# A change to a kernel

A Trainium2 kernel in raw Bass. Each change is traced through the code before it is run; then its result is given, and at the end why.

## The inputs

From the reference program:

~~~python
D_MODEL = 1024
BATCH = 1
SEQ = 1024
DEPTH = 2
CHUNK = 64
N_MIXERS = 2
N_SB_LAYERS = (DEPTH + 1) // 2
N_CV_LAYERS = DEPTH // 2
SB_HEADS = 16
SB_HEAD_DIM = D_MODEL // SB_HEADS
Q_BLOCK = 128
CONV_WIDTH = 31
N_EXPERTS = 16
N_GROUPS = 4
EXPERTS_PER_GROUP = N_EXPERTS // N_GROUPS
TOP_K = 2
D_EXPERT = 512
EXPERT_BLOCK = 256
NORM_EPS = 1e-6
kernel_name = "hybrid_stickbreak_conformer_groupmoe"
_drawn_inputs = setup_inputs
def setup_inputs(seed: int = 0) -> dict:
    key = jax.random.key(seed)
    ks = jax.random.split(key, 24)
    D, F, E = D_MODEL, D_EXPERT, N_EXPERTS
    nrm = lambda k, shape, s: jax.random.normal(k, shape, jnp.float32) * s
    return {
        "x": nrm(ks[0], (BATCH, SEQ, D), 1.0),
        "c": nrm(ks[1], (BATCH, D), 1.0),
        "norm1_g": 1.0 + nrm(ks[2], (DEPTH, D), 0.02),
        "norm2_g": 1.0 + nrm(ks[3], (DEPTH, D), 0.02),
        "w_ada": nrm(ks[4], (DEPTH, D, 6 * D), 0.5 * D ** -0.5),
        "b_ada": nrm(ks[5], (DEPTH, 6 * D), 0.02),
        "sb_w_qkv": nrm(ks[6], (N_SB_LAYERS, D, 3 * D), D ** -0.5),
        "sb_w_o": nrm(ks[7], (N_SB_LAYERS, D, D), D ** -0.5),
        "cv_w_in": nrm(ks[8], (N_CV_LAYERS, D, 2 * D), D ** -0.5),
        "cv_b_in": nrm(ks[9], (N_CV_LAYERS, 2 * D), 0.02),
        "cv_w_dw": nrm(ks[10], (N_CV_LAYERS, CONV_WIDTH, D), CONV_WIDTH ** -0.5),
        "cv_b_dw": nrm(ks[11], (N_CV_LAYERS, D), 0.02),
        "cv_ln_g": 1.0 + nrm(ks[12], (N_CV_LAYERS, D), 0.02),
        "cv_ln_b": nrm(ks[13], (N_CV_LAYERS, D), 0.02),
        "cv_w_out": nrm(ks[14], (N_CV_LAYERS, D, D), D ** -0.5),
        "cv_b_out": nrm(ks[15], (N_CV_LAYERS, D), 0.02),
        "w_router": nrm(ks[16], (D, E), D ** -0.5),
        "b_router": nrm(ks[17], (E,), 0.01),
        "moe_w_gate": nrm(ks[18], (DEPTH, E, D, F), D ** -0.5),
        "moe_w_up": nrm(ks[19], (DEPTH, E, D, F), D ** -0.5),
        "moe_w_down": nrm(ks[20], (DEPTH, E, F, D), F ** -0.5),
        "final_g": 1.0 + nrm(ks[21], (D,), 0.02),
    }
def setup_inputs(seed=0):
    import zlib
    import numpy as np
    out = dict(_drawn_inputs(seed))
    spreads = {}
    factors = {'cv_b_in': 4.233,
     'cv_b_dw': 3.283,
     'cv_ln_g': 3.633,
     'cv_ln_b': 4.353,
     'cv_b_out': 3.555,
     'final_g': 2.75}
    for name, (base, spread) in spreads.items():
        noise = np.random.default_rng([zlib.crc32(name.encode()), seed]).standard_normal(out[name].shape)
        drawn = base * np.exp(spread * noise) if base else spread * noise
        out[name] = __import__('jax').numpy.asarray(drawn.astype(out[name].dtype))
    for name, factor in factors.items():
        out[name] = (out[name] * factor).astype(out[name].dtype)
    return out
~~~

## The kernel

This version passes the check below. Parts that the changes do not touch are left out, as marked.

~~~python
from contextlib import ExitStack
import concourse.bass as bass
from concourse import mybir
P = 128
T, D, F, E = 1024, 1024, 512, 16
HEADS, HD = 16, 64
TT, DC = T // P, D // P
GROUPS, EPG = 4, 4
CW = 31
EPS = 1e-6
PIECE = DC * 512
ADA = 12
FIRST_ADA = 4
# ... lines 14 to 21 left out
PARTS = 4
# ... lines 23 to 25 left out
WIDTH = (P * FIRST, T - P * FIRST)
# ... lines 27 to 37 left out
def trunk(nc, x, c_col, b_ada, final_g, vec_cols, b_out, b_router, w_router, w_ada, w_qkv, w_o, w_in, w_out,
# ... lines 39 to 43 left out
    h_dram = [nc.dram_tensor(f"h_rows{l}", (T, D), f32, kind="Internal").ap() for l in range(2)]
    y_dram = [nc.dram_tensor(f"expert_rows{l}", (MAXBLK * UNIT, D), f32, kind="Internal").ap() for l in range(2)]
    ctx = ExitStack()
    with ctx:
        def sb(name, shape, dt=f32):
            return ctx.enter_context(nc.sbuf_tensor(name, shape, dt))
        def sem(name):
            return ctx.enter_context(nc.semaphore(name))
        xq = sb("xq", [P, TT, DC, P])
        kv = sb("kv", [P, 4 * PIECE])
        hT = sb("hT", [P, DC, T])
        ring = sb("ring", [P, 3, PIECE])
# ... lines 56 to 64 left out
        modc = sb("modc", [P, 6, 2, DC])
# ... lines 66 to 88 left out
        vslot = [kv[:, (2 + u) * PIECE:(3 + u) * PIECE] for u in range(2)]
        bias = oT[:, :, :].rearrange("p c t -> p (c t)").rearrange("p (u n) -> p u n", u=2)
        ada_first = [ring[:, 2, :], ring[:, 0, :], ring[:, 1, :], vslot[0]]
# ... lines 92 to 94 left out
        kT = kv[:, 0:2 * PIECE].rearrange("p (c t) -> p c t", c=DC)
        vt = kv[:, 2 * PIECE:4 * PIECE].rearrange("p (s f) -> p s f", s=TT)
        beta, omega, prob = hT[:, 0:2, :], hT[:, 2:4, :], hT[:, 4:6, :]
        probT = [hT[:, 6:8, :], ring[:, 2, D:3 * D].rearrange("p (u t) -> p u t", u=2)]
        oTs = [oT[:, :, :], bcA[:, :].rearrange("p (c t) -> p c t", c=DC)]
        UW = T + CW - 1
        u_all = kv[:, 0:DC * UW].rearrange("p (c t) -> p c t", c=DC)
        o_ = DC * UW
        xt = [kv[:, o_:o_ + FIRST * D].rearrange("p (t d) -> p t d", t=FIRST),
              ring[:, 1, 0:TILES[1] * D].rearrange("p (t d) -> p t d", t=TILES[1])]
        b_gated = ring[:, 1, 3 * D:4 * D]
# ... lines 106 to 116 left out
        hflat = hT[:, :, :].rearrange("p c t -> p (c t)")
# ... lines 118 to 123 left out
        spare = kv[:, 3 * PIECE:4 * PIECE]
        wset = [[ring[:, 0, :], ring[:, 1, :]], [kv[:, 0:PIECE], kv[:, PIECE:2 * PIECE]],
                [hflat[:, DC * P * 4:DC * P * 8], spare]]
        wdown = [[ring[:, 2, D * f:D * (f + 1)] for f in range(QUARTERS)],
                 [kv[:, 2 * PIECE + D * f:2 * PIECE + D * (f + 1)] for f in range(QUARTERS)],
# ... lines 129 to 137 left out
            spare[:, n * P:n * P + E * (TT + 1)].rearrange("p (e t) -> p e t", t=TT + 1) for n in (24, 26, 28))
        ps = ctx.enter_context(nc.psum_tensor("ps", [P, 8 * 512], f32))
        def bank(b, n=1):
            return ps[:, 512 * b:512 * (b + n)]
        const_made, quarters_made = sem("const_made"), sem("quarters_made")
        x_loaded, cols_loaded = [sem(f"x_loaded{h}") for h in range(2)], sem("cols_loaded")
# ... lines 144 to 149 stand in the diff
        bias_zeroed, ada_step, ada_summed, ada_reduced, row_kept = (
            sem("bias_zeroed"), sem("ada_step"), sem("ada_summed"), sem("ada_reduced"), sem("row_kept"))
        bc_loaded, gate_loaded, modc_loaded, modc_made = (sem("bc_loaded"), sem("gate_loaded"), sem("modc_loaded"),
                                                          sem("modc_made"))
        root_done = sem("root_done")
        sq_done, h_made, h_turned, h_kept, h_kept2 = (sem("sq_done"), sem("h_made"), sem("h_turned"), sem("h_kept"),
                                                      sem("h_kept2"))
        h_stored = [sem(f"h_stored{b}") for b in range(4)]
        at_loaded = [sem(f"at_loaded{k}") for k in range(3)]
        proj_done, proj_kept = sem("proj_done"), sem("proj_kept")
        z_done, sig_done, omega_done, scanned = sem("z_done"), sem("sig_done"), sem("omega_done"), sem("scanned")
        prob_made, prob_turned, probT_kept, av_done = (sem("prob_made"), sem("prob_turned"), sem("probT_kept"),
                                                       sem("av_done"))
        oT_kept, wo_done, wo_scaled, x_again, x_made = (sem("oT_kept"), sem("wo_done"), sem("wo_scaled"),
                                                        sem("x_again"), sem("x_made"))
        cv_loaded = [sem(f"cv_loaded{k}") for k in range(3)]
        values_done, gates_done, usig_done, u_done, conv_done = (
            sem("values_done"), sem("gates_done"), sem("usig_done"), sem("u_done"), sem("conv_done"))
        conv_turned, conv_kept, diag_made, taps_summed, taps_kept = (
            sem("conv_turned"), sem("conv_kept"), sem("diag_made"), sem("taps_summed"), sem("taps_kept"))
        ln_root, ln_scaled, bn_made, normed, turned_back, ln_done = (
            sem("ln_root"), sem("ln_scaled"), sem("bn_made"), sem("normed"), sem("turned_back"),
            sem("ln_done"))
        x_biased, shift_loaded = sem("x_biased"), [sem(f"shift_loaded{u}") for u in range(2)]
        out_done, out_kept, out_read, out_used = sem("out_done"), sem("out_kept"), sem("out_read"), sem("out_used")
        both = lambda name: [sem(f"{name}{l}") for l in range(2)]
# ... lines 176 to 178 left out
        bounds_made, table_summed, table_made = both("bounds_made"), both("table_summed"), both("table_made")
        w_loaded = [[sem(f"w_loaded{s}{k}") for k in range(3)] for s in range(3)]
        warmed, idx_made, idx_next = sem("warmed"), both("idx_made"), both("idx_next")
        x_gathered = [[sem(f"x_gathered{l}{u}") for u in range(2)] for l in range(2)]
        x_turned, x_scaled, xT_kept = both("x_turned"), both("x_scaled"), both("xT_kept")
# ... lines 184 to 190 stand in the diff
        final_made, out_stored = sem("final_made"), [sem(f"out_stored{b}") for b in range(2)]
        block = ctx.enter_context(nc.Block())
        MOD = [(0, 0, 1, 2), (0, 3, 4, 5), (1, 0, 1, 2), (1, 3, 4, 5), (0, 3, 4, 5), (1, 3, 4, 5)]
        def set_of(e):
            return e % 3 if e < E - 1 else 1
        def pieces_before(l, e):
            return l * sum(set_of(o) == set_of(e) for o in range(E)) + sum(set_of(o) == set_of(e) for o in range(e))
        def qk_bank(n):
            return 0 if n % 2 else 6
# ... lines 200 to 209 left out
        def turn_bank(n, t):
            return (2, 4, 2, 4, 2, 0, 2, 0)[t] if n == 3 else (0, 2, 0, 2, 4, 2, 4, 2)[t] if n == 0 else 0 if (n, t) == (2, TT - 1) else 2 * (t % 2)
        def turned_there(n, t):
            return max([k for k in range(t) if turn_bank(n, k) == turn_bank(n, t)], default=-1)
# ... lines 214 to 236 left out
        def reduced_after(cc):
            return sum(cc >= after for after in GROUP_AFTER)
# ... lines 239 to 248 left out
        def _(sp):
            sp.dma_start(cols[:, :], vec_cols).then_inc(cols_loaded, 16)
            sp.dma_start(wr[:, :, :], w_router).then_inc(cols_loaded, 16)
            sp.dma_start(brt[:, :], b_router.partition_broadcast(P)).then_inc(cols_loaded, 16)
            def load_x(h):
                tiles = slice(TT // 2 * h, TT // 2 * (h + 1))
                sp.dma_start(xq[:, tiles, :, :].rearrange("p t c j -> p t (c j)"),
# ... lines 256 to 271 stand in the diff
                if 2 <= j <= 4:
                    with sp.Fori(*((1, 4), (4, 7), (7, REST_ADA // 2))[j - 2]) as i:
                        for u in range(2):
                            sp.wait_ge(ada_summed, 2 * i + u - 1)
                            sp.dma_start(vslot[u], w_ada[ds(2 * i + u + FIRST_ADA, 1)].rearrange("a p n -> (a p) n")
                                         ).then_inc(ada_loaded[u], 16)
            for l in range(2):
                sp.wait_ge(stored[l], 16)
            def part(ap, q):
                return ap[:, PIECE // PARTS * q:PIECE // PARTS * (q + 1)]
            def load_gate_up(s, k, src):
                for q in range(PARTS):
# ... lines 284 to 320 left out
            sp.wait_ge(h_turned, 2 * TT)
# ... lines 322 to 340 left out
            for j in range(10):
# ... lines 342 to 351 left out
                for q in range(PARTS):
                    sp.dma_start(part(ring[:, j % 3, :], q), part(src, q)).then_inc(cv_loaded[j % 3], 16)
# ... lines 354 to 373 left out
        def _(pool):
# ... lines 375 to 403 left out
            def load_modc(n):
                l, shift, scale, gate = MOD[n]
                with nc.allow_non_contiguous_dma("a vector by its chunks, to columns"):
                    for k, j in enumerate((shift, scale)):
                        if n >= 4:
                            for q in range(QUARTERS):
                                pool.dma_start(modc[UNIT * q:UNIT * (q + 1), n, k, :],
                                               mod_quarter(l, j, q)).then_inc(modc_loaded, 16)
                        else:
                            pool.dma_start(modc[:, n, k, :], mod_col(l, j)).then_inc(modc_loaded, 16)
# ... lines 414 to 424 left out
            def store_rows(g):
                pool.wait_ge(row_kept, g + 1)
                for k in range(4):
                    m = FIRST_ADA + 4 * g + k
                    pool.dma_start(mod_dram[512 * m:512 * (m + 1)].unsqueeze(0), ada_out[32 * k:32 * k + 1, g % 2, :]
                                   ).then_inc(row_stored[g % 2], 16)
            for n in range(REST_ADA):
                if n >= 2:
                    pool.wait_ge(ada_summed, n - 1)
                pool.dma_start(bias[0:1, n % 2, :], b_ada[:, 512 * (FIRST_ADA + n):512 * (FIRST_ADA + n + 1)]
# ... lines 435 to 443 left out
            for qb in range(TT):
# ... lines 445 to 447 left out
                if qb in (3, 4):
                    if qb == 3:
                        pool.wait_ge(zeros_made, 1)
                    pool.dma_start(y_dram[qb - 3][MINBLK * E * UNIT:, :].rearrange("(b p) d -> p b d", p=P),
                                   ring[:, 2, 0:D].unsqueeze(1).to_broadcast([P, (MAXBLK - MINBLK * E) * UNIT // P, D])).then_inc(
                                       stored[qb - 3], 16)
            def moe(l):
# ... lines 455 to 481 left out
                pool.wait_ge(rows_stored[l], 1)
                for t in range(TT):
                    if t >= 4:
                        pool.wait_ge(x_added[l], t - 3)
                    for k in range(2):
# ... lines 487 to 493 stand in the diff
            pool.wait_ge(x_made, 2 * TT)
            store_h(1, TT - 1)
            load_gate_quarters(0, 5)
            moe(0)
            load_gate(1, 2)
            def make_taps(n):
                c = SUMMED[n][1]
                shape = [P, QUARTERS * TAP_SETS, 32]
                nc.gpsimd.tensor_tensor(tap_set.rearrange("p (s m) -> p s m", m=32),
                                        fold.unsqueeze(1).to_broadcast(shape),
                                        w_tap[:, 32 * c:32 * c + 32].unsqueeze(2).to_broadcast(shape),
                                        ALU.mult).then_inc(diag_made, 1)
# ... lines 506 to 520 left out
        def _(act):
# ... lines 522 to 525 left out
            def square(n, t):
                if n == 1:
                    spare_row = ring[:, 2, 3 * D:4 * D] if t < TT - 1 else bcB[:, :]
# ... lines 529 to 536 left out
            def norm_keep(n, t):
                act.wait_ge(h_turned, TT * n + t + 1)
                for c in range(4):
                    ins = nc.scalar.activation(hT[:, c, t * P:(t + 1) * P],
                                               bank(turn_bank(n, t))[:, c * P:(c + 1) * P], ACT.Identity,
                                               bias=modc[:, n, 0, c:c + 1], scale=modc[:, n, 1, c:c + 1])
                ins.then_inc(h_kept, 1)
# ... lines 544 to 546 left out
            def keep_rows(g):
                if g >= 2:
                    act.wait_ge(row_stored[g % 2], 64 * (g // 2))
                act.wait_ge(ada_reduced, g + 1)
                nc.scalar.activation(ada_out[:, g % 2, :], bank(4 + g % 2), ACT.Copy).then_inc(row_kept, 1)
            act.wait_ge(const_made, 2)
            for h in range(2):
                act.wait_ge(x_loaded[h], 16)
# ... lines 555 to 563 stand in the diff
                    keep_rows(kept)
                    kept += 1
                act.wait_ge(proj_done, cc + 1)
                src = bank(qk_bank(cc), 2)
                if cc < 8:
                    nc.scalar.activation(xq[:, :, cc, :], src.rearrange("p (t j) -> p t j", t=TT),
                                         ACT.Copy).then_inc(proj_kept, 1)
                else:
                    nc.scalar.activation(kT[:, cc - 8, :], src, ACT.Copy).then_inc(proj_kept, 1)
# ... lines 573 to 576 left out
            for t in range(TT):
                act.wait_ge(proj_done, 16 + 2 * (t + 1))
                nc.scalar.activation(vt[:, t, :], bank(qk_bank(t), 2), ACT.Copy).then_inc(proj_kept, 1)
# ... lines 580 to 592 left out
            def keep_turned(p, u):
# ... lines 594 to 597 left out
                for k in range(turn_chunks(qb)):
# ... lines 599 to 601 left out
                    nc.scalar.activation(probT[p % 2][:, u, n0:n1], bank(4 + n % 2)[:, 0:n1 - n0],
                                         ACT.Copy).then_inc(probT_kept, 1)
            def keep_outputs(group):
# ... lines 605 to 608 left out
                nc.scalar.activation(oTs[qb % 2][:, 4 * half:4 * half + 4, :],
                                     bank(6).rearrange("p (c t) -> p c t", c=4), ACT.Copy).then_inc(oT_kept, 1)
# ... lines 611 to 629 left out
            def moe(l):
# ... lines 631 to 654 left out
                nc.scalar.activation(ss[:, 0:1], eps[:, :], ACT.Copy).then_inc(rows_stored[l], 1)
# ... lines 656 to 658 left out
            act.wait_ge(modc_made, 4)
            for t in range(TT):
                norm_keep(1, t)
# ... lines 662 to 671 left out
            for t in range(TT + 2):
# ... lines 673 to 676 left out
                if t >= 2:
                    norm_keep(2, t - 2)
                if t == FIRST + 1:
                    gate(0)
            def keep_chunk(n):
                h, c = TURNED[n]
                act.wait_ge(conv_turned, n + 1)
                nc.scalar.activation(xt[h][:, :, c * P:(c + 1) * P],
                                     bank(0, 2)[:, 0:WIDTH[h]].rearrange("p (t j) -> p t j", j=P),
                                     ACT.Copy).then_inc(conv_kept, 1)
# ... lines 687 to 706 left out
            def keep_out(n):
                act.wait_ge(out_done, n + 1)
                nc.scalar.activation(xt[0][:, n // 2, 512 * (n % 2):512 * (n % 2) + 512], out_bank(n // 2, n % 2),
                                     ACT.Copy).then_inc(out_kept, 1)
            act.wait_ge(h_turned, 3 * TT)
# ... lines 712 to 771 left out
            norm_keep(3, 0)
            late_square(5)
            roots(3, 5)
            norm_keep(3, 1)
            norm_keep(3, 2)
            late_square(6)
            roots(3, 6)
            norm_keep(3, 3)
            norm_keep(3, 4)
            late_square(7)
            roots(3, 7)
            norm_keep(3, 5)
            keep_scores(1, 0)
            norm_keep(3, 6)
            norm_keep(3, 7)
# ... lines 787 to 792 left out
        def _(dve):
# ... lines 794 to 804 left out
            def norm_scale(n, t):
                dve.wait_ge(root_done, TT * n + t + 1)
                step(V.reciprocal(rstd[:, t:t + 1], rstd[:, t:t + 1]))
                if n == 4:
                    if t >= 2:
                        dve.wait_ge(out_stored[t % 2], 16 * (t // 2))
                    V.scalar_tensor_tensor(hbuf[t % 2], xtile(t), rstd[:, t:t + 1], bcA[:, :], ALU.mult,
                                           ALU.mult).then_inc(final_made, 1)
                    return
                if t >= 4 and n != 1:
                    dve.wait_ge(h_turned, TT * n + t - 3)
                    if n == 3:
                        dve.wait_ge(h_stored[t % 4], 16 * (TT // 4 + t // 4))
                V.tensor_scalar(hrow(n, t), xtile(t), rstd[:, t:t + 1], None, ALU.mult).then_inc(h_made, 1)
            def norm_keep(n, t):
                dve.wait_ge(h_turned, TT * n + t + 1)
                for c in range(4, DC):
                    ins = V.tensor_scalar(hT[:, c, t * P:(t + 1) * P], bank(turn_bank(n, t) + 1)[:, (c - 4) * P:(c - 3) * P],
                                          modc[:, n, 1, c:c + 1], modc[:, n, 0, c:c + 1], ALU.mult, ALU.add)
                ins.then_inc(h_kept2, 1)
            def make_modc(n):
                gain = norm_c[:, DC * n:DC * (n + 1)] if n < 4 else norm_quarters[:, DC * (n - 4):DC * (n - 3)]
                V.scalar_tensor_tensor(modc[:, n, 1, :], modc[:, n, 1, :], 1.0, gain,
                                       ALU.add, ALU.mult).then_inc(modc_made, 1)
            for t in range(4):
# ... lines 830 to 845 stand in the diff
                norm_keep(0, t)
            V.memset(oT[:, :, :], 0.0).then_inc(bias_zeroed, 1)
            dve.wait_ge(h_turned, TT)
            def sum_pieces(g, first=False):
                if not first:
# ... lines 851 to 857 stand in the diff
                            dve.wait_ge(ada_step, 28 * g + 7 * k + c)
                        ins = V.scalar_tensor_tensor(ada_sum[k], vslot[u][:, 512 * c:512 * c + 512],
                                                     cond[:, c:c + 1], ada_sum[k] if c else bias[:, u, :],
                                                     ALU.mult, ALU.add)
                        ins.then_inc(ada_step if c < DC - 1 else ada_summed, 1)
            sum_pieces(0, first=True)
            with dve.Fori(1, ADA_GROUPS) as g:
                sum_pieces(g)
            def probabilities(p, u):
                w, g = (p // DC + 1) * P, 2 * p + u
                dve.wait_ge(omega_done, g + 1)
                V.tensor_tensor_scan(pbuf[:, u, D - w:D][:, ::-1], omega[:, u, 0:w][:, ::-1], omega[:, u, 0:w], 1.0,
                                     ALU.mult, ALU.bypass).then_inc(scanned, 1)
# ... lines 871 to 874 left out
                V.tensor_tensor(prob[:, u, 0:w], beta[:, u, 0:w], pbuf[:, u, D - w + 1:D + 1],
                                ALU.mult).then_inc(prob_made, 1)
            def add_projection(qb, half):
                n, cs = 2 * qb + half, slice(512 * half, 512 * half + 512)
# ... lines 879 to 882 left out
                V.tensor_tensor(xt, wo_bank(qb, half), bcC[:, cs], ALU.mult).then_inc(wo_scaled, 1)
                dve.wait_ge(wo_scaled, n + 1)
                V.tensor_tensor(xt, xt, bcB[:, cs], ALU.add).then_inc(x_made, 1)
            dve.wait_ge(proj_done, 32)
            V.memset(ring[:, 2, 0:D], 0.0).then_inc(zeros_made, 1)
# ... lines 888 to 902 left out
            def moe(l):
# ... lines 904 to 927 left out
                biased = mark(V.tensor_tensor(sel, score, brt[:, :].unsqueeze(1).to_broadcast([P, TT, E]), ALU.add))
# ... lines 929 to 936 left out
                step(V.tensor_reduce(grouped(rank), beats, AX.X, ALU.add))
                step(V.scalar_tensor_tensor(grouped(best), grouped(rank), 2.0, s4, ALU.is_lt, ALU.mult))
                step(V.tensor_reduce(gs.rearrange("p t g -> p (t g)"), grouped(best), AX.X, ALU.add))
                step(V.tensor_reduce(top, gs, AX.X, ALU.max))
                step(V.tensor_tensor(same, gs, top.to_broadcast([P, TT, GROUPS]), ALU.is_equal))
                step(V.tensor_tensor(same, same, pref_g[:, :, :], ALU.mult))
# ... lines 943 to 946 left out
                both_picked = mark(V.scalar_tensor_tensor(
                    route_both[:, :, 1:].rearrange("p (g j) t -> p t g j", j=EPG), rank.rearrange(by_group, j=EPG), 2.0,
                    group.unsqueeze(3).to_broadcast([P, TT, GROUPS, EPG]), ALU.is_lt, ALU.mult))
                for k in range(2):
                    V.scalar_tensor_tensor(grouped(chosen[:, k, :, :]), grouped(rank), float(k), in_group, ALU.is_equal,
                                           ALU.mult)
                after(both_picked)
                flat = [ap.rearrange("p e t -> p (e t)") for ap in (route_run, reset, route_both)]
                V.tensor_tensor_scan(flat[0], flat[1], flat[2], 0.0, ALU.mult, ALU.add).then_inc(picked[l], 1)
                dve.wait_ge(counted[l], 1)
                step(V.tensor_scalar(slot_i[:, 0, :], bank(5)[:, P:P + E], float(UNIT - 1), None, ALU.add))
                step(V.tensor_single_scalar(slot_i[:, 1, :], slot_i[:, 0, :], -UNIT, ALU.bitwise_and))
                step(V.tensor_scalar(padded, slot_i[:, 1, :], float(UNIT * MINBLK), None, ALU.max))
                step(V.tensor_tensor_scan(ends, padded, zero, 0.0, ALU.add, ALU.add))
# ... lines 961 to 964 left out
                placed = mark(V.tensor_tensor(first_row, bank(5)[:, 0:P].rearrange("p (t e) -> p t e", t=TT),
                                              padded.unsqueeze(1).to_broadcast([P, TT, E]), ALU.add))
# ... lines 967 to 969 left out
                picked_rows = mark(V.tensor_tensor(products, first_row.unsqueeze(1).to_broadcast([P, 2, TT, E]), chosen,
                                                   ALU.mult))
                after(masked)
                made_even = mark(V.tensor_tensor(last, last, odd, ALU.add))
                after(picked_rows)
                summed = mark(V.tensor_reduce(wts[:, :, :], products, AX.X, ALU.add))
                after(made_even)
                pair = 0.5 / UNIT
                V.tensor_scalar(bounds[:, E + 1:E + 2], ends[0:1, E - 1:E], pair, None, ALU.mult)
                V.tensor_scalar(bounds[:, E + 2:E + 3], ends[0:1, E - 1:E], pair, -1.0, ALU.mult, ALU.add)
                V.tensor_scalar(bounds[:, E + 3:E + 4], ends[0:1, E - 1:E], pair, -2.0, ALU.mult, ALU.add)
                V.tensor_scalar(bounds[:, 1:E + 1], ends[0:1, :], 1.0 / UNIT, None, ALU.mult).then_inc(bounds_made[l], 1)
# ... lines 982 to 994 left out
                V.tensor_scalar(low_row, low_hot, tokid[:, 0:1], None, ALU.mult).then_inc(hot_made[l], 1)
                by_choice = [ap.rearrange("p (k t) s -> p k t s", k=2) for ap in (low_tile, low_hot)]
                V.tensor_tensor(by_choice[0], by_choice[1],
                                tile_first[:, :].unsqueeze(1).unsqueeze(3).to_broadcast([P, 2, TT, UNIT]),
                                ALU.mult).then_inc(hot_made[l], 1)
                dve.wait_ge(table_summed[l], 1)
                V.tensor_scalar(slot_tok[:, :], bank(6)[:, 0:TABLE], float(QUARTERS), quarter_of[:, 0:1], ALU.mult,
                                ALU.add).then_inc(table_made[l], 1)
                step(V.tensor_tensor(products, sc.unsqueeze(1).to_broadcast([P, 2, TT, E]), chosen, ALU.mult))
                step(V.tensor_reduce(wts[:, :, :], products, AX.X, ALU.add))
                total = top.rearrange("p t e -> p (t e)")
                step(V.tensor_tensor(total, wts[:, 0, :], wts[:, 1, :], ALU.add))
                step(V.reciprocal(total, total))
                step(V.tensor_tensor(wts[:, :, :], wts[:, :, :], total.unsqueeze(1).to_broadcast([P, 2, TT]), ALU.mult))
                moved, scaled = (modc[:, 4 + l, k, :].unsqueeze(2).to_broadcast([P, DC, UNIT]) for k in range(2))
                def scale_rows(b, u, gathers, first=False):
# ... lines 1011 to 1015 left out
                    V.tensor_tensor(xs_c, xs_c, scaled, ALU.mult).then_inc(x_scaled[l], 1)
                def move_rows(b):
                    dve.wait_ge(x_scaled[l], b + 1)
                    V.tensor_tensor(xT, xs_c, moved, ALU.add).then_inc(xT_kept[l], 1)
                def gated_half(b):
                    dve.wait_ge(silu_done[l], b + 1)
                    V.tensor_tensor(ha, sg, bank(0)[:, P:2 * P], ALU.mult).then_inc(ha_made[l], 1)
# ... lines 1023 to 1025 left out
                def keep_y(b, half):
                    dve.wait_ge(down_done[l], b + 1)
                    V.tensor_tensor(yo[half], bank(6)[:, 0:QUARTER],
                                    bcC[:, 0:QUARTER], ALU.mult).then_inc(y_kept[l], 1)
                dve.wait_ge(modc_made, 6)
# ... lines 1031 to 1063 left out
                    dve.wait_ge(haT_kept[l], 2 * before + u)
                    gated_half(2 * before + u)
                    dve.wait_ge(y_stored[l][1 - u], 16 * QUARTERS * (before if u else two_before))
                    keep_y(2 * two_before + 1 + u, 1 - u)
                    turn_ha(2 * before + u)
# ... lines 1069 to 1075 stand in the diff
                                       ALU.add).then_inc(x_added[l], 1)
            norm_keep(1, 0)
            norm_scale(1, TT - 1)
            for t in range(1, TT):
                norm_keep(1, t)
            dve.wait_ge(const_made, 6)
            V.tensor_copy(lane[:, :], iota_i[:, :])
            moe(0)
            for t in range(TT + 2):
# ... lines 1085 to 1088 left out
                if t >= 2:
                    norm_keep(2, t - 2)
            V.memset(u_all[:, :, 0:CW - 1], 0.0)
            V.tensor_reduce(fold, ident[:, :].rearrange("p (j m) -> p m j", j=TAPS), AX.X, ALU.add).then_inc(diag_made, 1)
            def gated(i):
# ... lines 1094 to 1097 left out
                V.scalar_tensor_tensor(in_parts(h, u_all[:, c, at:at + WIDTH[h]]), parts(h, values_bank(i)),
                                       b_in_c[:, c:c + 1], in_parts(h, usig[:, i % 2, 0:WIDTH[h]]), ALU.add,
                                       ALU.mult).then_inc(u_done, 1)
# ... lines 1101 to 1109 left out
            def scales(g, n):
                dve.wait_ge(ln_root, g + n)
                step(V.reciprocal(ln_rstd[:, g:g + n], ln_var[:, g:g + n]))
                V.scalar_tensor_tensor(ln_shift[:, g:g + n], bn_all[:, g:g + n, 0], -1.0,
                                       ln_rstd[:, g:g + n], ALU.mult, ALU.mult).then_inc(ln_scaled, n)
            gated(0)
            for d, (h, c) in enumerate(VECTOR):
# ... lines 1117 to 1120 left out
                for k in range(CW):
# ... lines 1122 to 1129 left out
                    if k == 0:
                        ins = V.tensor_scalar(new, old, w_dw_c[:, c, 0:1], b_dw_c[:, c:c + 1], ALU.mult, ALU.add)
                    else:
                        ins = V.scalar_tensor_tensor(new, old, w_dw_c[:, c, k:k + 1], new, ALU.mult, ALU.add)
# ... lines 1134 to 1136 left out
            def add_output(t):
                y = xt[0][:, t, :] if t < FIRST else y_new
                if t < FIRST:
                    dve.wait_ge(out_kept, 2 * t + 2)
                    step(V.tensor_tensor(y, y, bcC[:, :], ALU.mult))
                else:
                    for half in range(2):
                        n, cs = 2 * t + half, slice(512 * half, 512 * half + 512)
                        dve.wait_ge(out_done, n + 1)
                        V.tensor_tensor(y[:, cs], out_bank(t, half), bcC[:, cs], ALU.mult).then_inc(out_read, 1)
# ... lines 1147 to 1149 left out
                V.tensor_tensor(xtile(t), xtile(t), y, ALU.add).then_inc(out_used, 1)
            def add_bias(t):
                step(V.tensor_tensor(xtile(t), xtile(t), b_gated, ALU.add))
            dve.wait_ge(gate_loaded, 96)
            dve.wait_ge(bc_loaded, 16)
            step(V.tensor_tensor(b_gated, b_gated, bcC[:, :], ALU.mult))
# ... lines 1156 to 1167 left out
            V.tensor_tensor(xtile(TT - 1), xtile(TT - 1), b_gated, ALU.add).then_inc(x_biased, 1)
# ... lines 1169 to 1172 left out
            norm_keep(3, 0)
            norm_scale(3, 4)
            norm_keep(3, 1)
            norm_scale(3, 5)
            add_output(6)
            norm_keep(3, 2)
            norm_scale(3, 6)
            norm_keep(3, 3)
            norm_keep(3, 4)
            add_output(7)
            norm_keep(3, 5)
            norm_scale(3, 7)
            norm_keep(3, 6)
            norm_keep(3, 7)
# ... lines 1187 to 1190 left out
                    combine(1, t)
                if t:
                    norm_scale(4, t - 1)
        @block.tensor
        def _(pe):
# ... lines 1196 to 1207 stand in the diff
                ins.then_inc(ada_used, 1)
            def turn_modulation(n):
                pe.wait_ge(ada_row, n + 1)
                for c in range(4 * n, 4 * n + 4):
                    ins = mm(bank(4)[:, c:c + 1], kv[:, c * P:(c + 1) * P], ones[:, 0:1], start=True, stop=True)
                if n == FIRST_ADA - 1:
                    ins.then_inc(row_turned, 1)
            def turn(n, t):
                pe.wait_ge(h_made, TT * n + t + 1)
                if n == 1 and t == 1:
                    pe.wait_ge(wo_scaled, 2 * TT)
                if turned_there(n, t) >= 0:
                    turned(n, turned_there(n, t))
                for c in range(DC):
                    ins = nc.tensor.transpose(bank(turn_bank(n, t), 2)[:, c * P:(c + 1) * P],
                                              hrow(n, t)[:, c * P:(c + 1) * P], ident[:, :])
                ins.then_inc(h_turned, 1)
            def turned(n, t):
                pe.wait_ge(h_kept, TT * n + t + 1)
                pe.wait_ge(h_kept2, TT * n + t + 1)
            def logits(n, half):
                tiles = range(TT // 2 * half, TT // 2 * (half + 1))
                for t in tiles:
                    turned(n, t)
                for c in range(DC):
                    for g, t in enumerate(tiles):
                        ins = mm(bank(4 + half)[32 * g:32 * g + 32, 0:P], wr[:, c, :], hT[:, c, t * P:(t + 1) * P],
                                 start=(c == 0), stop=(c == DC - 1), skip_group_check=True)
                ins.then_inc(logits_done[n // 2], 1)
# ... lines 1237 to 1243 stand in the diff
            modulation(0)
            turn(0, 0)
            modulation(1)
            turn_modulation(0)
# ... lines 1248 to 1267 stand in the diff
                j, q = cc // 4, cc % 4
                if q == 0:
                    pe.wait_ge(at_loaded[j % 3], 16 * (j // 3 + 2))
                if cc >= 2:
                    pe.wait_ge(proj_kept, cc - 1)
                for half in range(2):
                    if cc >= 2 or half:
                        ins = project_rows(cc, half, range(DC))
                ins.then_inc(proj_done, 1)
                while reduced < reduced_after(cc):
# ... lines 1278 to 1280 left out
                    for k in range(4):
                        ins = mm(bank(4 + reduced % 2)[32 * k:32 * k + 32, :], ones[:, 0:32], ada_sum[k], start=True,
# ... lines 1283 to 1285 left out
            for t in range(TT):
                if t == 0:
                    pe.wait_ge(at_loaded[1], 48)
                    pe.wait_ge(at_loaded[2], 48)
                pe.wait_ge(proj_kept, 15 + t)
                for half in range(2):
                    for c in range(DC):
                        ins = mm(bank(qk_bank(t) + half), hT[:, c, t * P:(t + 1) * P],
                                 ring[:, (4 + half) % 3, 512 * c:512 * c + 512], start=(c == 0), stop=(c == DC - 1))
                    ins.then_inc(proj_done, 1)
            def scores(p):
# ... lines 1297 to 1301 left out
                for n0 in range(0, w, 512):
                    n1 = min(w, n0 + 512)
                    for u in range(2):
                        mm(z_of(p, u)[:, n0:n1], xq[HD * u:HD * u + HD, qb, c, :], kT[HD * u:HD * u + HD, c, n0:n1],
                           start=True, stop=n1 < w)
                for u in range(2):
                    mm(z_of(p, u)[:, w - P:w], identb[:, :], maskb[:, :], start=False, stop=True).then_inc(z_done, 1)
# ... lines 1309 to 1319 left out
            def values(p):
# ... lines 1321 to 1324 left out
                for s in range(qb + 1):
                    for u in range(2):
                        at = c * P + HD * u
                        ins = mm(bank(6)[HD * u:HD * u + HD, (c % 4) * P:(c % 4 + 1) * P], vt[:, s, at:at + HD],
# ... lines 1329 to 1331 left out
            def project(qb, half, chunks):
                for c in chunks:
                    if c == 0:
                        if qb == 0 and half == 0:
                            pe.wait_ge(at_loaded[0], 64)
                            pe.wait_ge(at_loaded[1], 64)
# ... lines 1338 to 1343 left out
                    ins = mm(wo_bank(qb, half), oTs[qb % 2][:, c, :], ring[:, half, 512 * c:512 * c + 512],
# ... lines 1345 to 1366 left out
            def moe(l):
# ... lines 1368 to 1372 left out
                mm(bank(5)[:, P:P + E], ones[:, :], route_run[:, :, TT], start=True, stop=True)
                mm(bank(5)[:, 0:P], upper[:, :], route_both[:, :, 1:].rearrange("p e t -> p t e"), start=True, stop=False)
                mm(bank(5)[:, 0:P], ones[:, :], route_run[:, :, 0:TT].rearrange("p e t -> p t e"), start=False,
# ... lines 1376 to 1381 left out
                for k, low in enumerate((low_row, low_tile)):
                    pe.wait_ge(hot_made[l], k + 1)
                    for n in range(2 * TT):
                        for q in range(QUARTERS):
                            ins = mm(bank(6)[UNIT * q:UNIT * (q + 1), 0:TABLE], low[:, n, :], high_hot[:, n, :],
# ... lines 1387 to 1409 left out
                def expert(e):
                    s, pieces = set_of(e), 16 * PARTS * (pieces_before(l, e) + 1)
                    first = ends[e - 1] if e else 0
                    for k in range(2):
                        pe.wait_ge(w_loaded[s][k], pieces)
# ... lines 1415 to 1417 left out
                    with pe.Fori(first + 1, ends[e]) as b:
                        gate_up(b, s)
                        pe.wait_ge(w_loaded[s][2], pieces)
# ... lines 1421 to 1434 left out
            def gated_input(i, part):
# ... lines 1436 to 1438 left out
                if c % 4 == 0:
                    pe.wait_ge(cv_loaded[j % 3], 16 * PARTS * (j // 3 + 1))
# ... lines 1441 to 1463 left out
            def sum_taps(n):
# ... lines 1465 to 1474 left out
                for i in range(TAP_SETS):
                    rows = 32 * min(TAPS, CW - TAPS * i)
                    for b in range(2 - h):
                        for q in range(QUARTERS):
                            ins = mm(bank(sums_bank(n) + b)[32 * q:32 * q + 32, 0:w],
# ... lines 1480 to 1497 left out
            def project_out(t, half):
                n = 2 * t + half
                if n < 2:
                    if half:
                        pe.wait_ge(taps_kept, len(SUMMED))
                    pe.wait_ge(cv_loaded[(8 + half) % 3], 16 * PARTS * ((8 + half) // 3 + 1))
# ... lines 1504 to 1510 left out
                for c in range(DC):
                    ins = mm(out_bank(t, half), hT[:, c, t * P:(t + 1) * P],
                             ring[:, (8 + half) % 3, 512 * c:512 * c + 512], start=(c == 0), stop=(c == DC - 1))
                ins.then_inc(out_done, 1)
            gated_input(0, 0)
            turn(2, FIRST)
            turn(2, FIRST + 1)
            gated_input(0, 1)
            turn(2, FIRST + 2)
            turned(2, TT - 1)
# ... lines 1521 to 1555 left out
            turn(3, 0)
            project_out(6, 0)
            turn(3, 1)
            project_out(6, 1)
            turn(3, 2)
            project_out(7, 0)
            turn(3, 3)
            turn(3, 4)
            project_out(7, 1)
            turn(3, 5)
            logits(3, 0)
            turn(3, 6)
            turn(3, 7)
            logits(3, 1)
            moe(1)
def kernel(**inputs):
    import numpy as np
    import concourse.bacc as bacc
    from concourse.bass_utils import run_bass_kernel_spmd
    a = {k: np.asarray(v) for k, v in inputs.items()}
    def pieces(w, k, order=None):
# ... lines 1577 to 1582 stand in the diff
        return v.reshape(QUARTERS, DC, UNIT).transpose(0, 2, 1).reshape(P, DC)
    def rows(w, k):
        return np.ascontiguousarray(w.reshape(-1, k, P, w.shape[-1]).transpose(0, 2, 1, 3)).reshape(-1, P, k * w.shape[-1])
    def gate_up(gate, up):
        halves = [v.reshape(-1, QUARTERS, DC, UNIT, 2, 2, P).transpose(0, 2, 1, 3, 4, 5, 6).reshape(-1, DC, P, 2, 2, P)
                  for v in (gate, up)]
        w = np.stack(halves, axis=5).transpose(0, 3, 2, 1, 4, 5, 6)
        return np.ascontiguousarray(w).reshape(-1, P, DC * 512)
    shifts = np.pad(a["cv_w_dw"][0][:, :D // 2], ((0, 1), (0, 0))).reshape(TAP_SETS, TAPS, 4, QUARTERS, 32)
    dw = a["cv_w_dw"][0].reshape(CW, DC, P).transpose(2, 1, 0).reshape(P, DC * CW)
    data = {
        "x": a["x"].reshape(T, D),
        "c_col": col(a["c"]),
        "b_ada": a["b_ada"].reshape(1, -1),
        "final_g": a["final_g"],
        "vec_cols": np.concatenate([col(a["c"]), col(a["cv_b_in"]), dw, col(a["cv_b_dw"]), col(a["cv_ln_g"]),
                                    col(a["cv_ln_b"])]
                                   + [col(a[f"norm{k}_g"][l]) for l in range(2) for k in (1, 2)]
                                   + [col(a["b_ada"].reshape(-1)[0:2 * D])]
                                   + [quarter_col(a["norm2_g"][l]) for l in range(2)], axis=1),
        "b_out": a["cv_b_out"].reshape(D),
# ... lines 1604 to 1610 stand in the diff
        "w_gate_up": gate_up(a["moe_w_gate"], a["moe_w_up"]),
        "w_down": rows(a["moe_w_down"].reshape(-1, QUARTERS, F // P, UNIT, D).transpose(0, 2, 1, 3, 4), F // P),
        "w_taps": shifts.transpose(1, 4, 2, 3, 0).reshape(P, P),
    }
    nc = bacc.Bacc("TRN2", target_bir_lowering=False, num_devices=1)
    arrays, args = {}, []
    for name, v in data.items():
        v = np.ascontiguousarray(v)
        arrays[f"in_{name}"] = v
        args.append(nc.dram_tensor(f"in_{name}", v.shape, mybir.dt.from_np(v.dtype), kind="ExternalInput").ap())
    out = nc.dram_tensor("out_x", (T, D), mybir.dt.float32, kind="ExternalOutput").ap()
    trunk(nc, *args, out)
    r = run_bass_kernel_spmd(nc, [arrays], core_ids=[0])
    return r.results[0]["out_x"].reshape(1, T, D)
~~~

## The check

Each version is built for the chip and then run in the instruction-level simulator with its race detector on. The run must end, and the outputs must be finite and agree with the reference within bounds. A version can fail by a data race, a semaphore race, a deadlock, NaN or inf, wrong values, a read of memory that it has not written, or a refusal by the build. The simulator fills memory that was never written with NaN and refuses most reads of bytes that still belong to an earlier tile. The race detector takes semaphore waits and drains, with what follows from them, as order. Queue order serves between TensorE's matmuls and transposes, except in the row-tile case below; on another engine it does not order a compute instruction's write after an earlier compute instruction's read, whatever the distance. It also counts as data races, when nothing orders them, two engines on one PSUM bank and 32-partition quadrant, reads included; two matmuls from different row tiles of one tiling mode into one bank and quadrant; and two Pool instructions in which different Q7 cores both read or both write the same 16 partitions, the cores being counted from each operand's start partition. A wait on an engine's compute instruction covers its earlier compute instructions. Most reads of SBUF or PSUM bytes last written under another tensor's name are refused, padding included.

## Change 1, to the kernel above

~~~diff
--- before.py
+++ after.py
@@ -144,6 +144,7 @@
         cond_made = sem("cond_made")
         zeros_made = sem("zeros_made")
         ada_loaded = [sem(f"ada_loaded{u}") for u in range(2)]
+        last_loaded, first_cols_loaded, chunk_made = sem("last_loaded"), sem("first_cols_loaded"), sem("chunk_made")
         bias_loaded = [sem(f"bias_loaded{u}") for u in range(2)]
         row_stored = [sem(f"row_stored{u}") for u in range(2)]
         ada_used, ada_row, row_turned = sem("ada_used"), sem("ada_row"), sem("row_turned")
@@ -184,7 +185,7 @@
         up_done, silu_done, ha_made, haT_kept = both("up_done"), both("silu_done"), both("ha_made"), both("haT_kept")
         down_done, y_kept = both("down_done"), both("y_kept")
         stored = both("stored")
-        y_gathered = [[sem(f"y_gathered{l}{b}") for b in range(4)] for l in range(2)]
+        y_gathered = [sem(f"y_gathered{b}") for b in range(4)]
         x_added, rows_stored = both("x_added"), both("rows_stored")
         y_stored = [[sem(f"y_stored{l}{u}") for u in range(2)] for l in range(2)]
         dve_step, g_loaded = sem("dve_step"), sem("g_loaded")
@@ -256,16 +257,22 @@
                              x[P * TT // 2 * h:P * TT // 2 * (h + 1), :].rearrange("(t p) d -> p t d", p=P)
                              ).then_inc(x_loaded[h], 16)
             load_x(0)
-            for n in range(FIRST_ADA):
-                sp.dma_start(ada_first[n], w_ada[n]).then_inc(ada_loaded[0] if n == 3 else at_loaded[(n + 2) % 3], 16)
+            for n in range(FIRST_ADA - 1):
+                sp.dma_start(ada_first[n], w_ada[n]).then_inc(at_loaded[(n + 2) % 3], 16)
+            for q in range(PARTS):
+                quarter = slice(PIECE // PARTS * q, PIECE // PARTS * (q + 1))
+                sp.dma_start(ada_first[3][:, quarter], w_ada[3][:, quarter]).then_inc(last_loaded, 16)
             for j in range(8):
                 if j < 3:
                     sp.wait_ge(ada_used, (2, 3, 4)[j])
                 else:
                     sp.wait_ge(proj_done, (4, 8, 12, 16, 32)[j - 3])
-                sp.dma_start(ring[:, j % 3, :], w_qkv[j] if j < 6 else w_o[j - 6]).then_inc(at_loaded[j % 3], 16)
                 if j == 0:
+                    sp.dma_start(ring[:, 0, 0:D], w_qkv[0][:, 0:D]).then_inc(first_cols_loaded, 16)
                     load_x(1)
+                    sp.dma_start(ring[:, 0, D:PIECE], w_qkv[0][:, D:PIECE]).then_inc(at_loaded[0], 16)
+                else:
+                    sp.dma_start(ring[:, j % 3, :], w_qkv[j] if j < 6 else w_o[j - 6]).then_inc(at_loaded[j % 3], 16)
                 if j == 2:
                     for u in range(2):
                         sp.dma_start(vslot[u], w_ada[FIRST_ADA + u]).then_inc(ada_loaded[u], 16)
@@ -487,7 +494,7 @@
                         pool.indirect_dma_start(
                             out=ygat[t % 4][:, k, :], out_offset=None, in_=y_dram[l],
                             in_offset=bass.IndirectOffsetOnAxis(ap=dest[:, k, t:t + 1], axis=0)
-                        ).then_inc(y_gathered[l][t % 4], 16)
+                        ).then_inc(y_gathered[t % 4], 16)
             for t in range(TT - 1):
                 store_h(1, t)
             nc.gpsimd.iota(iota_i[:, :], pattern=[[1, P]], base=0, channel_multiplier=0).then_inc(const_made, 1)
@@ -555,9 +562,15 @@
                 for t in range(TT // 2 * h, TT // 2 * (h + 1)):
                     square(0, t)
                 roots(0, TT // 2 * h, TT // 2)
-                act.wait_ge(modc_made, 1)
                 for t in range(TT // 2 * h, TT // 2 * (h + 1)):
-                    norm_keep(0, t)
+                    if h:
+                        act.wait_ge(modc_made, 1)
+                        norm_keep(0, t)
+                    else:
+                        act.wait_ge(h_turned, t + 1)
+                        nc.scalar.activation(hT[:, 0:4, t * P:(t + 1) * P],
+                                             bank(turn_bank(0, t)).rearrange("p (c j) -> p c j", c=4), ACT.Copy
+                                             ).then_inc(h_kept, 1)
             kept = 0
             for cc in range(16):
                 while kept < reduced_after(cc - 1):
@@ -830,16 +843,29 @@
                 norm_scale(0, t)
             dve.wait_ge(cols_loaded, 48)
             step(V.tensor_scalar(b_ada_c[:, DC:2 * DC], b_ada_c[:, DC:2 * DC], 1.0, None, ALU.add))
+            def keep_raw(t):
+                dve.wait_ge(h_turned, t + 1)
+                V.tensor_copy(hT[:, 4:8, t * P:(t + 1) * P],
+                              bank(turn_bank(0, t) + 1).rearrange("p (c j) -> p c j", c=4)).then_inc(h_kept2, 1)
             for n in range(FIRST_ADA):
+                if n == 3:
+                    keep_raw(2)
+                    keep_raw(3)
                 dve.wait_ge(ada_used, n + 1)
                 V.tensor_copy(kv[:, 512 * n:512 * n + 512], bank(4 + n)).then_inc(ada_row, 1)
+                if n < 2:
+                    keep_raw(n)
             dve.wait_ge(row_turned, 1)
             step(V.tensor_tensor(modc[:, 0, 1, :], bank(4)[:, DC:2 * DC], b_ada_c[:, DC:2 * DC], ALU.add))
             V.tensor_tensor(modc[:, 0, 0, :], bank(4)[:, 0:DC], b_ada_c[:, 0:DC], ALU.add)
             V.tensor_tensor(modc[:, 0, 1, :], modc[:, 0, 1, :], norm_c[:, 0:DC], ALU.mult).then_inc(modc_made, 1)
             dve.wait_ge(modc_made, 1)
-            for t in range(TT // 2):
-                norm_keep(0, t)
+            dve.wait_ge(h_kept, TT // 2)
+            dve.wait_ge(h_kept2, TT // 2)
+            for c in range(DC):
+                first_half = hT[:, c, 0:T // 2]
+                V.tensor_scalar(first_half, first_half, modc[:, 0, 1, c:c + 1], modc[:, 0, 0, c:c + 1], ALU.mult,
+                                ALU.add).then_inc(chunk_made, 1)
             for t in range(TT // 2, TT):
                 norm_scale(0, t)
             for t in range(TT // 2, TT):
@@ -851,7 +877,7 @@
                     dve.wait_ge(ada_reduced, g)
                 for k in range(4):
                     u = k % 2
-                    dve.wait_ge(ada_loaded[u], 32 * g + 16 * (k // 2) + 32 - 16 * u)
+                    dve.wait_ge(ada_loaded[u], 32 * g + 16 * (k // 2) + 16)
                     dve.wait_ge(bias_loaded[u], 32 * g + 16 * (k // 2) + 16)
                     for c in range(DC):
                         if c:
@@ -1069,7 +1095,7 @@
                 dve.wait_ge(y_stored[l][1], 16 * QUARTERS * before)
                 keep_y(2 * pairs - 1, 1)
             def combine(l, t):
-                dve.wait_ge(y_gathered[l][t % 4], 32 * (t // 4 + 1))
+                dve.wait_ge(y_gathered[t % 4], 32 * (TT // 4 * l + t // 4 + 1))
                 step(V.scalar_tensor_tensor(xtile(t), ygat[t % 4][:, 0, :], wts[:, 0, t:t + 1], xtile(t), ALU.mult,
                                             ALU.add))
                 V.scalar_tensor_tensor(xtile(t), ygat[t % 4][:, 1, :], wts[:, 1, t:t + 1], xtile(t), ALU.mult,
@@ -1196,12 +1222,12 @@
             mm = nc.tensor.matmul
             pe.wait_ge(cond_made, 2)
             def modulation(n):
-                if n == 3:
-                    pe.wait_ge(ada_loaded[0], 16)
-                else:
+                if n < 3:
                     pe.wait_ge(at_loaded[(n + 2) % 3], 16)
                 for c in range(DC):
                     q = c % QUARTERS
+                    if n == 3 and c % (DC // PARTS) == 0:
+                        pe.wait_ge(last_loaded, 16 * (c // (DC // PARTS) + 1))
                     ins = mm(bank(4 + n)[32 * q:32 * q + 32, :], cond_wide[:, c, :],
                              ada_first[n][:, 512 * c:512 * c + 512],
                              start=(c < QUARTERS), stop=(c >= QUARTERS), skip_group_check=True)
@@ -1237,7 +1263,9 @@
             def project_rows(cc, half, chunks):
                 j, q = cc // 4, cc % 4
                 for c in chunks:
-                    ins = mm(bank(qk_bank(cc) + half), ring[:, j % 3, 512 * c + P * q:512 * c + P * q + P],
+                    if half == 0 and cc == 0:
+                        pe.wait_ge(chunk_made, c + 1)
+                    ins = mm(bank(qk_bank(cc) + half), ring[:, j % 3, D * q + P * c:D * q + P * c + P],
                              hT[:, c, 512 * half:512 * half + 512], start=(c == 0), stop=(c == DC - 1))
                 return ins
             pe.wait_ge(const_made, 2)
@@ -1248,20 +1276,20 @@
             turn(0, 1)
             modulation(2)
             turn_modulation(1)
+            turn(0, 2)
+            turn(0, 3)
             modulation(3)
             turn_modulation(2)
             turn_modulation(3)
-            turn(0, 2)
-            turn(0, 3)
-            turned(0, TT // 2 - 1)
+            pe.wait_ge(first_cols_loaded, 16)
+            project_rows(0, 0, range(DC))
             pe.wait_ge(at_loaded[0], 32)
-            project_rows(0, 0, range(DC))
+            project_rows(1, 0, range(6))
             turn(0, 4)
             turn(0, 5)
-            project_rows(1, 0, range(DC // 2))
+            project_rows(1, 0, range(6, DC))
             turn(0, 6)
             turn(0, 7)
-            project_rows(1, 0, range(DC // 2, DC))
             turned(0, TT - 1)
             reduced = 0
             for cc in range(16):
@@ -1577,6 +1605,9 @@
         w = w.reshape(-1, k, P, w.shape[-1] // 512, 512).transpose(0, 3, 2, 1, 4)
         w = w.reshape(-1, P, k * 512)
         return np.ascontiguousarray(w if order is None else w[order])
+    def by_columns(w):
+        qk = w[:4].reshape(4, P, DC, 4, P).transpose(0, 1, 3, 2, 4).reshape(4, P, DC * 512)
+        return np.concatenate([qk, w[4:]])
     def col(v):
         return v.reshape(-1, P).T
     def quarter_col(v):
@@ -1604,7 +1635,7 @@
         "b_router": a["b_router"],
         "w_router": np.pad(a["w_router"].reshape(DC, P, E).transpose(1, 0, 2), ((0, 0), (0, 0), (0, 32 - E))),
         "w_ada": pieces(a["w_ada"], DC),
-        "w_qkv": pieces(a["sb_w_qkv"], DC),
+        "w_qkv": by_columns(pieces(a["sb_w_qkv"], DC)),
         "w_o": pieces(a["sb_w_o"], DC),
         "w_in": pieces(a["cv_w_in"], DC, [2, 0, 3, 1]),
         "w_out": pieces(a["cv_w_out"], DC),
~~~

### Trace

1. Hunks in order.
- Semaphores: three new ones, `last_loaded`, `first_cols_loaded`, `chunk_made`.
- `y_gathered`: from eight semaphores to four, shared by both layers.
- SP prologue: `w_ada[3]` into `ada_first[3]` (`vslot[0]`) as four DMAs on `last_loaded`. `w_qkv[0]` into ring slot 0 as columns 0:1024 on `first_cols_loaded`, and the rest on `at_loaded[0]`.
- Pool: gathers increment the shared `y_gathered[t % 4]`.
- ACT: for tiles 0-3, raw copies of banks 0/2 into `hT[:, 0:4]`.
- DVE: `keep_raw` for chunks 4-7, then eight in-place scalings with `chunk_made`.
- DVE `sum_pieces` threshold and `combine` threshold.
- PE: `modulation(3)` waits inside its loop; `project_rows` has new offsets and a chunk wait; the prologue is reordered.
- Host: `by_columns`.

2. `y_gathered`. Per layer, slot b gets two gathers for t=b and two for t=b+4, so 64. Waits are `32 * (TT // 4 * l + t // 4 + 1)`: l=0 gives 32, 64; l=1 gives 96, 128. The t=b+4 gathers are behind `pool.wait_ge(x_added[l], t - 3)`, so tile b has been combined. Layer 1 gathers stand behind `rows_stored[1]`, at the end of a layer that depends on layer 0's combined rows. Each wait has one possible set of increments. The semaphore total falls by one (minus four, plus three).

3. `ada_loaded`. The old load n=3 gave slot 0 an extra 16; it is gone. For g, k the load index is i = 2g + k//2, and 16(i+1) = 32g + 16(k//2) + 16. First trip 16, k=2 gives 32, g=1 k=0 gives 48. That equals the new threshold for both u.

4. `at_loaded`. Loads n=0,1,2 give slots 2,0,1 a 16 each. The j=0 remainder brings slot 0 to 32, and PE waits for 32 before `project_rows(1, ...)`. Ring slot 0 was last read by `modulation(1)`; SP waits for `ada_used` 2 before either DMA. `first_cols_loaded` carries one DMA and one wait at 16. `vslot[0]` is reloaded at j=2 after `ada_used` 4. These agree.

5. Layout. Piece j of `w[:4]`, viewed as (P, DC, 4, P) and transposed to (P, 4, DC, P), puts chunk c of quarter q at 1024q + 128c, exactly `D * q + P * c`. For cc=0 that is columns 0:1024, the first DMA. For cc=15: j=3, q=3, c=7 ends at 4096. V pieces 4 and 5 keep their old layout, read at `512 * c`. Values fit.

6. Does reordering the raw copies break PSUM order or deadlock? `turn_bank(0, t)` is 0,2,0,2,4,2,4,2. DVE runs: row 0, raw 0, row 1, raw 1, row 2, raw 2, raw 3, row 3. PE runs: mod 0, turn 0, mod 1, row turn 0, turn 1, mod 2, row turn 1, turns 2 and 3, mod 3. `turn(0, 2)` needs `h_kept` 1 and `h_kept2` 1; ACT's copy no longer needs `modc_made`, and raw 0 needs only turn 0. Raw 2 and 3 need turns 2 and 3, which precede mod 3 on PE. No cycle. ACT reads banks 0/2 and DVE reads 1/3, so no shared bank.

7. The in-place scaling. DVE waits `modc_made` 1, `h_kept` 4 and `h_kept2` 4, then rewrites `hT[:, c, 0:512]`; the operands are fp32 SBUF with pointer scalars. PE waits `chunk_made` c+1 for cc=0, half 0, reaching 8 before cc=1. Its own ACT and DVE writers for tiles 4-7 use columns 512 and up. The removed `turned(0, 3)` is covered transitively by `chunk_made`.

8. Banks after that. cc=0 goes to bank 6, whose reader (row 2) was waited for by `turn_modulation(2)`. cc=1 goes to bank 0; its raw readers are covered by `chunk_made`. `turn(0, 4)` takes banks 4/5, whose last DVE readers (the modc ops, row 1) precede `chunk_made`. Turns 5, 6 and 7 wait on tiles 3, 4 and 5. No turn touches bank 0 while the cc=1 group is split at chunk 6. ACT for h=1 still has `act.wait_ge(modc_made, 1)`. Closed.

9. `last_loaded`. SP issues four DMAs back to back with nothing between them:
`sp.dma_start(ada_first[3][:, quarter], ...).then_inc(last_loaded, 16)`, q=0..3. Each is [128, 1024]. PE waits at c=0: 16; c=2: 32; c=4: 48; c=6: 64. Quarter q covers chunks 2q and 2q+1, so the ranges match the intent.
Question: does 16 mean quarter 0 has landed? All four are in flight on one semaphore. A 128-partition copy uses 16 engines, each adding 1 when its share lands. The Trainium skill, in DMA: Bandwidth & Descriptors, says completion is not FIFO per issuing engine, and that with two DMAs in flight on one semaphore a later one's early increments can fill the count. Engine 0 may have posted for quarters 0 and 1 while engine 15 has posted none; the sum reaches 16 with part of quarter 0 absent. The same holds for 32 and 48. Only 64, the total, is unambiguous.

10. Does anything else order them? The loop over q has no wait, and the next SP wait, `ada_used` at j=0, comes after all four. On PE, `modulation(3)` follows `modulation(0..2)`, which wait on `at_loaded`, separate semaphores on other DMAs; these say nothing about the quarters. `turn(0, 2)` and `turn(0, 3)` are behind ACT, DVE and loads other than the quarters. So the wait at 16 can be met by increments of four different DMAs.

11. Is this form used elsewhere in the printed code? Multi-part loads there wait for the whole: `cv_loaded` at `16 * PARTS * (...)`, `w_loaded` at `16 * PARTS * (...)`, `cols_loaded` at 48. Where `at_loaded` is met at 48, the previous load was consumed before the next was issued. Intermediate thresholds with several DMAs outstanding occur only in the new code.

12. Weighing. The reused `y_gathered`, the layout, the raw copies and the PSUM banks all hold. The defect is the partial waits on `last_loaded`, present on every schedule since the issue has no gates. It lies in the prologue, ahead of everything else. Bytes of `vslot[0]` might also be called a data race with the PE read, but the root and most direct report is a wait that different increments can meet. If simulated queues completed strictly in order and the detector credited that, it would pass; that is the residual doubt. Forecast: a semaphore race on `last_loaded`.

Verdict before the run: it fails with a semaphore race (chance of passing: 13 in 100).

### Result

The version failed with a semaphore race.

~~~text
SemaphoreRace: PE (I-6480) waits for semaphore $109 last_loaded >= 16, which can be met by SP (I-59) (incremented it to 16) and also by SP (I-62) (incremented it to 64): on hardware the wait may pass after either.
~~~

## Trying a fix

Step 9 of the trace found this fault. In the message SP (I-59) is quarter 0, which brings `last_loaded` ($109) to 16, and SP (I-62) is quarter 3, which brings it to 64; PE (I-6480) is the wait at c=0. Each quarter needs a semaphore that no other in-flight load increments.

~~~diff
--- before.py
+++ after.py
@@ -145,5 +145,6 @@
         zeros_made = sem("zeros_made")
         ada_loaded = [sem(f"ada_loaded{u}") for u in range(2)]
-        last_loaded, first_cols_loaded, chunk_made = sem("last_loaded"), sem("first_cols_loaded"), sem("chunk_made")
+        last_loaded = ada_loaded + [sem(f"last_loaded{u}") for u in range(2)]
+        first_cols_loaded, chunk_made = sem("first_cols_loaded"), sem("chunk_made")
         bias_loaded = [sem(f"bias_loaded{u}") for u in range(2)]
         row_stored = [sem(f"row_stored{u}") for u in range(2)]
@@ -262,5 +263,5 @@
             for q in range(PARTS):
                 quarter = slice(PIECE // PARTS * q, PIECE // PARTS * (q + 1))
-                sp.dma_start(ada_first[3][:, quarter], w_ada[3][:, quarter]).then_inc(last_loaded, 16)
+                sp.dma_start(ada_first[3][:, quarter], w_ada[3][:, quarter]).then_inc(last_loaded[q], 16)
             for j in range(8):
                 if j < 3:
@@ -878,5 +879,5 @@
                 for k in range(4):
                     u = k % 2
-                    dve.wait_ge(ada_loaded[u], 32 * g + 16 * (k // 2) + 16)
+                    dve.wait_ge(ada_loaded[u], 32 * g + 16 * (k // 2) + 32)
                     dve.wait_ge(bias_loaded[u], 32 * g + 16 * (k // 2) + 16)
                     for c in range(DC):
@@ -1228,5 +1229,5 @@
                     q = c % QUARTERS
                     if n == 3 and c % (DC // PARTS) == 0:
-                        pe.wait_ge(last_loaded, 16 * (c // (DC // PARTS) + 1))
+                        pe.wait_ge(last_loaded[c // (DC // PARTS)], 16)
                     ins = mm(bank(4 + n)[32 * q:32 * q + 32, :], cond_wide[:, c, :],
                              ada_first[n][:, 512 * c:512 * c + 512],
~~~

Quarters 0 and 1 use `ada_loaded`, quarters 2 and 3 two new semaphores, so the total equals that of the passing kernel. The next `ada_loaded` increments follow `ada_used` 4, hence the PE waits at 16; DVE thresholds rise by 16 to 32, 48, 64. The main risks are a left-out wait on `ada_loaded` and a second fault, hidden until now, in the raw copies or the reordered prologue. The trace's steps on those hold, so a pass is likely. Chance of passing: 86 in 100.

The patched version passed the check.

The run confirms the patched version as a whole, on the simulator and not on a chip; it does not test the raised DVE thresholds alone. It cures the fault: each quarter is awaited by its full 16 on `last_loaded[q]`, where nothing else can be in flight. All four early starts stay, and the DVE waits add no order, since the next loads already follow `ada_used` 4. "Each quarter needs a semaphore" is too strong: a wait between issues would also serve. The printed lines show no second place to mend.

## Why change 1 failed

The deciding rule is in the message and in the Trainium skill, "DMA: Bandwidth & Descriptors": engines finish independently, and two DMAs in flight on one semaphore can fill each other's count. Before the change, `w_ada[3]` was one DMA on `ada_loaded[0]`, awaited by its full 16, and the next load on that semaphore came only after `ada_used` 4.

A chip could be harmed: the same page reports stale partitions on trn2 from this pattern, and here PE could read part of `vslot[0]` before its data lands. The stale read in this kernel is not run.

The trace in hindsight. The trace's forecast was right. Steps 9 and 10 decided it, and both hold. Step 2's side statement, "The semaphore total falls by one (minus four, plus three)", recounts correctly. Step 12's doubt, that the detector might credit strict queue order, is settled: it does not. The patched version keeps the new column layout, raw copies, in-place scaling and shared `y_gathered`, so steps 4 to 8 and the `y_gathered` part of step 2 agree with its pass. Step 3's thresholds were right for the failing version; the patch raises them by 16 because it puts one quarter on each `ada_loaded`.

To carry over. When one load is split into several DMAs so that a consumer can start early, check at each wait that no DMA beyond those it counts can be in flight on the same semaphore, unless an order puts that DMA after the increments which that wait counted. Parts that are awaited separately need their own semaphores, or an order that puts each later part after the earlier wait or after the increments which that wait counted.
